# A change to a kernel

A Trainium2 kernel in raw Bass. Each change is traced through the code before it is run; then its result is given, and at the end why.

## The inputs

From the reference program:

~~~python
D_MODEL = 2048
BATCH = 1
SEQ = 256
DEPTH = 2
DEC_BATCH = 8
DEC_SEQ = 8
PAST_LEN = 2048
PAGE_SIZE = 128
HEAD_DIM = 64
A_DIM = D_MODEL // 4
B_DIM = D_MODEL // 4
C_DIM = D_MODEL // 2
A_HEADS = A_DIM // HEAD_DIM
B_HEADS = B_DIM // HEAD_DIM
C_Q_HEADS = C_DIM // HEAD_DIM
C_KV_HEADS = 2
C_GROUP = C_Q_HEADS // C_KV_HEADS
MIX_DIM = A_DIM + B_DIM + C_DIM
C_KV_DIM = C_KV_HEADS * HEAD_DIM
A_BRANCHES = ((128, 1), (512, 4), (2048, 16))
A_MAX_WINDOW = 2048
C_WINDOW = 128
BLOCK = 128
ROPE_THETA = 500000.0
ROPE_DIM = HEAD_DIM // 4
B_DECAY_LORA = 96
B_AAA_LORA = 96
B_GATE_LORA = 64
B_COLS = 3 * B_DIM + B_DECAY_LORA + B_AAA_LORA + B_GATE_LORA
IN_COLS = 3 * A_DIM + B_COLS + C_DIM + 2 * C_KV_DIM
IN_SPLITS = (A_DIM, 2 * A_DIM, 3 * A_DIM, 3 * A_DIM + B_COLS, 3 * A_DIM + B_COLS + C_DIM, 3 * A_DIM + B_COLS + C_DIM + C_KV_DIM)
B_SPLITS = (B_DIM, 2 * B_DIM, 3 * B_DIM, 3 * B_DIM + B_DECAY_LORA, 3 * B_DIM + B_DECAY_LORA + B_AAA_LORA)
~~~

The reference program's inputs, by name, type and shape:

~~~text
x_prompt: float32 [1, 256, 2048]
x_sample: float32 [8, 8, 2048]
cache_a_k: float32 [2, 8, 2048, 8, 64]
cache_a_v: float32 [2, 8, 2048, 8, 64]
cache_c_k: float32 [2, 8, 128, 2, 64]
cache_c_v: float32 [2, 8, 128, 2, 64]
state_b_wkv: float32 [2, 8, 8, 64, 64]
state_b_shift: float32 [2, 8, 1792]
g_mix: float32 [2, 2048]
w_in: float32 [2, 2048, 4608]
w_out: float32 [2, 2048, 2048]
b_mu: float32 [2, 1792]
b_w0: float32 [2, 512]
b_w2: float32 [2, 96, 512]
b_a0: float32 [2, 512]
b_a2: float32 [2, 96, 512]
b_g2: float32 [2, 64, 512]
b_k_k: float32 [2, 512]
b_k_a: float32 [2, 512]
b_r_k: float32 [2, 512]
b_lnx_w: float32 [2, 512]
b_lnx_b: float32 [2, 512]
c_sink: float32 [2, 2, 8]
g_ffn: float32 [2, 2048]
w_gate: float32 [2, 2048, 5632]
w_up: float32 [2, 2048, 5632]
w_down: float32 [2, 5632, 2048]
g_final: float32 [2048]
~~~

## The kernel

This version passes the check below. Parts that the changes do not touch are left out, as marked.

~~~python
import math
from contextlib import ExitStack
import numpy as np
import concourse.bass as bass
from concourse import mybir
ALU = mybir.AluOpType
ACT = mybir.ActivationFunctionType
AX_X = mybir.AxisListType.X
F32 = mybir.dt.float32
F32R = mybir.dt.float32r
P = 128
D = 2048
DEPTH = 2
SEQ = 256
NB = 8
TS = 8
NS = NB * TS
TOK = SEQ + NS
KT = D // P
HD = 64
DFF = 5632
FC = 11
NCH = DFF // P // FC
PAST = 2048
B_COLS = 1792
LORA_W, LORA_A, LORA_G = 96, 96, 64
SCALE = HD ** -0.5
NEG = -1.0e30
DECAY = -math.exp(-0.5)
GN_EPS = 64e-5
QA, KA, VA, BR, QC, KC, VC = 0, 4, 8, 12, 26, 34, 35
NP_TILES = 36
G_MIX, G_FFN, MU, W0, A0, KK, KA_, RK_, LNW, LNB, G_FIN, N_PAR = 0, 16, 32, 46, 50, 54, 58, 62, 66, 70, 74, 90
LEVELS = (2, 4, 8, 16, 32)
FFN = [("gu", 0)] + [x for c in range(1, NCH) for x in (("gu", c), ("down", c - 1))] + [("down", NCH - 1)]
def constants():
    parts, at = [], {}
    def put(name, a):
        a = np.asarray(a, np.float64).reshape(a.shape[0], -1)
        full = np.zeros((P, a.shape[1]))
        full[:a.shape[0]] = a
        at[name] = (sum(x.shape[1] for x in parts), a.shape[1])
        parts.append(full)
# ... lines 44 to 55 left out
    pos = np.concatenate([np.arange(SEQ), np.tile(PAST + np.arange(TS), NB)]).astype(np.float32)
# ... lines 57 to 64 left out
    def branches(dist):
        n = ((dist >= 0) & (dist <= 128)) * 1 + ((dist >= 0) & (dist <= 512) & (dist % 4 == 0)) * 1
        n = n + ((dist >= 0) & (dist <= 2048) & (dist % 16 == 0)) * 1
        return np.where(n > 0, np.log(np.maximum(n, 1)), NEG)
    def window(dist):
        return np.where((dist >= 0) & (dist <= 128), 0.0, NEG)
# ... lines 71 to 79 left out
    def own_of(seq, f):
        return np.where(seq == key[None, :] // TS, f(dist), NEG)
# ... lines 82 to 87 left out
    def pair(size):
        return ((s // (2 * size) == c // (2 * size)) & (s // size % 2 == 0) & (c // size % 2 == 1)) * 1.0
# ... lines 90 to 101 left out
    def __init__(self):
        self.n = {}
    def __call__(self, sem, by=1):
        self.n[id(sem)] = self.n.get(id(sem), 0) + by
        return self.n[id(sem)]
def segments():
    out, n = [], 0
    for l in range(DEPTH):
        for kind, c, blocks, kt, nd in (
            [("in", 0, 26, KT, 1), ("inq", 0, 8, KT, 2), ("inkv", 0, 2, KT, 1), ("out", 0, 16, KT, 3)]
            + [(kind, c, 2 * FC, KT, 1) if kind == "gu" else (kind, c, 16, FC, 1) for kind, c in FFN]
        ):
            out.append((l, kind, c, n, blocks, kt, nd))
            n += blocks
    return out
def build(nc, I, O, at):
    ctx = ExitStack()
    with ctx:
        base = [1152]
        def region(size):
            o = base[0]
            base[0] += size
            return o
        def place(name, shape, offset, dt=F32):
            return nc.alloc_sbuf_tensor_at(name, shape, dt, offset=offset)
        ncon = max(o + n for o, n in at.values())
        RX, RC, RP, RH, RW = region(20480), region(-(-ncon // 8) * 32), region(46080), region(40960), region(49152)
        RS, RM, RK = region(30720), region(1472), region(10240)
# ... lines 130 to 138 left out
        hh = place("hh", [P, KT, TOK], RH, F32R)
# ... lines 140 to 142 left out
        wh = [place(f"wh{i}", [P, KT, P], RW + 16384 + 8192 * i, F32R) for i in range(2)]
        wl = [place(f"wl{i}", [P, KT, P], RW + 32768 + 8192 * i, F32R) for i in range(2)]
# ... lines 145 to 170 left out
        kts_ = [kt_, place("kt1", [P, 512], RH + 15360)]
        S0P = place("S0P", [P, 4, P], RW + 40960)
        uu, tnv, nvs = (place(n, [P, 512], RW + 43008 + 2048 * i) for i, n in enumerate(("uu", "tnv", "nvs")))
        eA, eB, eR = (place(n, [P, 4, 2, P], RP + 20480 + 4096 * i) for i, n in enumerate(("eA", "eB", "eR")))
        mkb = [place(f"mk{i}", [P, NB * (P + TS) + HD], RP + 20480 + 4608 * i) for i in range(2)]
        mk = [m[:, 0:NB * P].rearrange("p (b c) -> p b c", b=NB) for m in mkb]
        mkd = [[m[:, j * HD:j * HD + NB * (P + TS)].rearrange("p (b c) -> p b c", b=NB) for j in range(2)] for m in mkb]
        pc = place("pc", [P, 4, 12], RP + 20480 + 12288)
        MT, WT, TT, ET, ZZ, NTm, RBm = (place(n, [P, 1024], RS + 4096 * i) for i, n in enumerate(
            ("MT", "WT", "TT", "ET", "ZZ", "NTm", "RBm")))
        tat = place("tat", [P, 512], RS + 28672)
        lora = [place(f"lora{i}", [P, 512], RS + 2048 * i) for i in range(4)]
        S0in = place("S0in", [P, NB, 4, P], RS + 8192)
        ux, vx = ([place(f"{n}{j}", [NS, 2, NB, HD], RS + (12288, 0)[j] + 4096 * i) for j in range(2)] for i, n in enumerate(("ux", "vx")))
        Sout = place("Sout", [P, NB, 4, HD], RP + 20480)
        SoutP = place("SoutP", [P, 4, HD], RP + 28672)
        stmp = place("stmp", [P, 512], RS + 20480)
        shr = place("shr", [126, P], RS + 30208)
        cK = [place(f"cK{i}", [P, 10, 512], RH if i == 0 else RW) for i in range(2)]
        cV = [place(f"cV{i}", [P, 10, 512], (RH if i == 0 else RW) + 20480) for i in range(2)]
        ktr = [place(f"ktr{i}", [P, 512], RW + 40960 + 2048 * i if i < 3 else RK + 2048 * (i - 3)) for i in range(8)]
        omC = place("omC", [P, 2, P], RW + 47104)
        q0 = RP + 20480
        qdA = [place(f"qdA{i}", [P, 4, 2, 64], q0 + 2048 * i) for i in range(2)]
        qdC = [place(f"qdC{i}", [P, 2, 2, 8, TS], q0 + 4096 + 1024 * i) for i in range(2)]
        ckc = [place(f"ckc{i}", [P, P], q0 + 6144 + 512 * i) for i in range(2)]
        cvc = [place(f"cvc{i}", [P, P], q0 + 7168 + 512 * i) for i in range(2)]
        ptC = place("ptC", [P, 2, 2, P], q0 + 8192)
        om = place("om", [P, 256], q0 + 10240)
        tk = [place(f"tk{i}", [P, 3, n], RS + o) for i, (n, o) in enumerate(((512, 0), (512, 6144), (256, 12288)))]
        ptA = place("ptA", [P, 11, P], RS)
        smA = [place(f"smA{i}", [P, 1344], RS + 15360 + 5376 * i) for i in range(2)]
# ... lines 203 to 205 left out
        qp = [place(f"qp{i}", [P, SEQ], RS + 23040 + 1024 * i) for i in range(4)]
        rt = place("rt", [P, 2, TOK], RH + 38400)
        nm = [place(f"nm{i}", [P, 2], RS + 29184 + 64 * i) for i in range(3)]
        sums = [place(f"sums{i}", [P, 2], RS + 29376 + 64 * i) for i in range(3)]
# ... lines 210 to 214 left out
        PS = ctx.enter_context(nc.psum_tensor("PS", [P, 8, 512], F32))
        def C(name, rows=P, cols=None):
            o, n = at[name]
            return con[0:rows, o:o + (cols or n)]
# ... lines 219 to 226 left out
        sem = {n: ctx.enter_context(nc.semaphore("s_" + n)) for n in names}
        segs = segments()
        block = ctx.enter_context(nc.Block())
        landed, count = {}, 0
        for (l, kind, c, n0, blocks, kts, nd) in segs:
            landed[n0] = count
            count += 16 * nd * (blocks // 2)
        def start_of(l, kind, c=0):
            return next(x[3] for x in segs if x[:3] == (l, kind, c))
        def seg(l, kind, c=0):
            return next(x for x in segs if x[:3] == (l, kind, c))
        layer_first = [start_of(l, "in") for l in range(DEPTH)]
        TURNS, GROUPS = 26, 7
        def group_of(g):
            return g // TURNS * GROUPS + min(g % TURNS // 4, GROUPS - 1)
        ROTATED = [slice(t, min(t + 2, end)) for t0, end in ((QA, VA), (QC, VC)) for t in range(t0, end, 2)]
        QUADS = ((0, 4), (4, 4), (8, 2))
        @block.sync
        def _(sp):
            want = Tally()
            outs = Tally()
            def load(j, l, kind, c, b):
                r = raw[j]
                inc = sem[f"w{j}"]
                if kind in ("in", "inkv"):
                    w = I["w_in"][l].rearrange("(k p) n -> p k n", p=P)
                    c0 = 0 if kind == "in" else KC * P
# ... lines 254 to 268 left out
            def load_gu(j, l, c, i):
                w = I["w_gate" if j == 0 else "w_up"][l].rearrange("(k p) n -> p k n", p=P)
                sp.dma_start(raw[j][:], w[:, :, bass.ds(i * P + c * FC * P, P)]).then_inc(sem[f"w{j}"], 16)
            def stream(l, kind, c=0):
                _, _, _, n0, blocks, kts, nd = seg(l, kind, c)
                def pair(i, first):
                    for j in range(2):
                        if not (first and n0 == 0):
                            sp.wait_ge(sem["wl"], 2 * i + (n0 + j - 1))
                        load_gu(j, l, c, i) if kind == "gu" else load(j, l, kind, c, 2 * i + j)
                pair(0, True)
                if blocks > 2:
                    with sp.Fori(1, blocks // 2) as i:
                        pair(i, False)
# ... lines 283 to 287 left out
            for l in range(DEPTH):
# ... lines 289 to 311 left out
                sp.dma_start(O["new_shift_sample"][l].rearrange("b (r c) -> (b r) c", c=P), shr[14:126, :]).then_inc(sem["out"], 16)
                sp.wait_ge(sem["Soc"], 9 * l + 9)
                for h2 in range(2):
                    for b in range(NB):
                        sp.dma_start(O["new_wkv_sample"][l, b].rearrange("(f h) i j -> h i f j", h=2)[h2],
                                     Sout[h2 * HD:(h2 + 1) * HD, b]).then_inc(sem["souts"], 16)
                    sp.dma_start(O["new_wkv_prompt"][l, 0].rearrange("(f h) i j -> h i f j", h=2)[h2],
                                 SoutP[h2 * HD:(h2 + 1) * HD]).then_inc(sem["souts"], 16)
                def cache(b, which, quad):
                    s = sem[f"c{which}{quad}"]
                    dst, small = (cK, ckc) if which == "K" else (cV, cvc)
                    rows = I["cache_a_" + which.lower()][l, b].rearrange("r h d -> r (h d)")
                    old = rows[0:1536].rearrange("(j g r) c -> j g r c", j=3, r=16)
                    new = rows[1536:2048].rearrange("(p r) c -> p r c", p=P)
                    for j in range(2 * quad, min(2 * quad + 2, 5)):
                        to = dst[b % 2][:, 2 * j:2 * j + 2, :]
                        if j < 3:
                            src = old[j, :, 0:8, :].rearrange("g (r i) c -> g r (i c)", i=2)
                            sp.dma_start(to.rearrange("p i c -> p (i c)"), src).then_inc(s, 16)
                        else:
                            sp.dma_start(to, new[:, 2 * j - 6:2 * j - 4, :]).then_inc(s, 16)
                    if quad == (2 if which == "K" else 0):
                        sp.dma_start(small[b % 2][:], I["cache_c_" + which.lower()][l, b].rearrange("r h d -> r (h d)")).then_inc(s, 16)
                sp.wait_ge(sem["rw"], l + 1)
                sp.wait_ge(sem["souts"], 16 * 18 * (l + 1))
                for which in "KV":
                    for quad in range(3):
                        cache(0, which, quad)
                        cache(1, which, quad)
                sp.wait_ge(sem["kvc"], 9 * (l + 1))
                sp.dma_start(snk[:], I["c_sink"][l].rearrange("k g -> (k g)").unsqueeze(1).unsqueeze(2).broadcast_to([16, TS, 1])).then_inc(sem["snk"], 16)
# ... lines 343 to 349 left out
                                  ("new_c_k_sample", tk[2][0:NS, 2, 0:P]), ("new_c_v_sample", tk[2][0:NS, 2, P:2 * P])):
                    sp.dma_start(O[name][l].rearrange("b t h d -> (b t) (h d)"), src).then_inc(sem["out"], 16)
                def next_keys(q):
                    for quad in range(3):
                        sp.wait_ge(sem["ktp"], TURNS * (4 * l + q - 1) + (8 * (quad + 1) if quad < 2 else TURNS))
                        cache(2 * q, "K", quad)
                        cache(2 * q + 1, "K", quad)
                def next_values(q):
                    for quad in range(3):
                        sp.wait_ge(sem["pvq"], 3 * (4 * l + q - 1) + quad + 1)
                        cache(2 * q, "V", quad)
                        cache(2 * q + 1, "V", quad)
                next_keys(1)
                next_keys(2)
                next_values(1)
                next_keys(3)
                next_values(2)
                next_values(3)
                sp.wait_ge(sem["out"], 16 * 12 * (l + 1))
                sp.wait_ge(sem["ktp"], TURNS * 4 * (l + 1))
                stream(l, "out")
                for kind, c in FFN:
                    stream(l, kind, c)
            for q in range(3):
                sp.wait_ge(sem["finc"], (5, 6, 6)[q])
                sp.wait_ge(sem["fina"], (5, 5, 6)[q])
                if q < 2:
                    sp.dma_start(O["y_prompt"][0, q * P:(q + 1) * P, :], yout[q][:]).then_inc(sem["fin"], 16)
                else:
# ... lines 379 to 383 left out
        def _(pool):
            def low_parts(n):
                for g in (1, 2):
                    pool.wait_ge(sem["hh"], 4 * (4 * (n // 2) + n % 2 * 3) + g + 1)
                    x = slice(4 * g, 4 * g + 4)
                    pool.tensor_tensor(hl[:, x], ht[g][:], hh[:, x].bitcast(F32), ALU.subtract).then_inc(sem["hlp"], 1)
            for l in range(DEPTH):
                if l:
# ... lines 392 to 395 left out
                low_parts(2 * l)
                pool.wait_ge(sem["xl"], l + 1)
                pool.memset(keep[:], 1.0).then_inc(sem["pool"], 1)
                pool.wait_ge(sem["pool"], 3 * l + 1)
# ... lines 400 to 404 left out
                pool.wait_ge(sem["pool"], 3 * l + 2)
                pool.tensor_tensor(xv, xv, pT[:, BR + 8:BR + 12], ALU.add).then_inc(sem["xs"], 1)
                pool.wait_ge(sem["cl"], l + 1)
                pool.tensor_tensor(dA[:], cl[:], lw[:], ALU.subtract).then_inc(sem["clr"], 1)
# ... lines 409 to 465 left out
                for q in range(NB // 2):
# ... lines 467 to 476 left out
                    a.then_inc(sem["qbd"], 1)
                pool.wait_ge(sem["hh"], 16 * l + 8)
                pool.wait_ge(sem["pvq"], 12 * (l + 1))
                for g, t0 in ((2, QC), (3, QC + 4)):
                    pool.tensor_tensor(hl[:, 4 * g:4 * g + 4, 0:SEQ], pT[:, t0:t0 + 4, 0:SEQ], hh[:, 4 * g:4 * g + 4, 0:SEQ].bitcast(F32), ALU.subtract).then_inc(sem["hpp"], 1)
                low_parts(2 * l + 1)
        @block.scalar
        def _(act):
            want = Tally()
            def take(name, by=1):
                act.wait_ge(sem[name], want(sem[name], by))
            def split(n0, i, j, kts, nd):
                act.wait_ge(sem[f"w{j}"], 16 * nd * i + (landed[n0] + 16 * nd))
                if not (n0 == 0 and isinstance(i, int) and i == 0):
                    act.wait_ge(sem["mm"], 2 * i + (n0 + j - 1))
                act.activation(wh[j][:, 0:kts], raw[j][:, 0:kts], ACT.Copy).then_inc(sem["wh"], 1)
            def stream(l, kind, c=0, ready=False, ahead=None):
                _, _, _, n0, blocks, kts, nd = seg(l, kind, c)
                if not ready:
                    split(n0, 0, 0, kts, nd)
                def pair(i, last):
                    split(n0, i, 1, kts, nd)
                    if kind == "gu":
                        act.wait_ge(sem["mm"], 2 * i + (n0 + 1))
                        act.activation(ge[:], PS[:, 0, 0:TOK], ACT.Exp, scale=-1.0).then_inc(sem["gexp"], 1)
                    if not last:
                        split(n0, i + 1, 0, kts, nd)
                    elif ahead:
                        _, _, _, m0, _, k2, d2 = seg(*ahead)
                        split(m0, 0, 0, k2, d2)
                if blocks > 2:
                    with act.Fori(0, blocks // 2 - 1) as i:
                        pair(i, False)
                pair(blocks // 2 - 1, True)
            def squares():
                for g in range(4):
                    act.activation(sq[:, 4 * g:4 * g + 4], xT[:, 4 * g:4 * g + 4], ACT.Square).then_inc(sem["sq"], 1)
            def root(x):
                take("vr")
                act.activation(x[:], x[:], ACT.Sqrt).then_inc(sem["sd"], 1)
            def hi_parts():
                root(rsb)
                for g in range(4):
                    take("ht")
                    act.activation(hh[:, 4 * g:4 * g + 4], ht[g % 3][:], ACT.Copy).then_inc(sem["hh"], 1)
            for q in range(12):
                take("xtr")
# ... lines 524 to 528 left out
            for l in range(DEPTH):
# ... lines 530 to 635 left out
                def key_tiles(q):
                    for t in range(TURNS):
                        if q == 1 and t in (4, 8):
                            exps(0, t == 4)
                        g = TURNS * (4 * l + q) + t
                        n = QUADS[t // 8][1] * P if t < 24 else P
                        take("ktp")
                        if g >= 8:
                            act.wait_ge(sem["sc"], group_of(g - 8) + 1)
                        act.activation(ktr[g % 8][:, 0:n], PS[:, 4 + g % 2, 0:n], ACT.Copy).then_inc(sem["ktc"], 1)
                def exps(q, first=None):
                    i = q % 2
                    if first in (None, True):
                        take("bnm")
                        act.activation(smA[i][:], smA[i][:], ACT.Exp, bias=snm[i][:, 0:1], accum_out=ssu[i][:, 0:1])
                    if first in (None, False):
                        for b2 in range(2):
                            act.activation(smC[i][:, b2], smC[i][:, b2], ACT.Exp, bias=snm[i][:, 1 + b2:2 + b2], accum_out=ssu[i][:, 1 + b2:2 + b2])
                        act.activation(ssk[i][:], snm[i][:, 1:3], ACT.Exp, bias=snk[:, 0:1]).then_inc(sem["bex"], 1)
                act.wait_ge(sem["snk"], 16 * (l + 1))
                key_tiles(0)
                for q in range(NB // 2):
# ... lines 658 to 661 left out
                    for r in range(4):
# ... lines 663 to 667 left out
                            act.activation(ptA[:, 8:10], bank[:, 0:2], ACT.Copy)
                            a = act.activation(ptA[0:NS, 10], bank[0:NS, 2], ACT.Copy)
                        else:
                            bank = PS[:, 7, :].rearrange("p (b k c) -> p b k c", b=2, k=2)
                            act.activation(ptC[:, :, 0], bank[:, :, 0], ACT.Copy)
                            a = act.activation(ptC[0:NS, :, 1], bank[0:NS, :, 1], ACT.Copy)
                        a.then_inc(sem["ptd"], 1)
                    if q < NB // 2 - 1:
                        exps(q + 1)
                act.wait_ge(sem["ktp"], TURNS * 4 * (l + 1))
                for g, t0 in enumerate((QA, BR, QC, QC + 4)):
                    act.activation(hh[:, 4 * g:4 * g + 4, 0:SEQ], pT[:, t0:t0 + 4, 0:SEQ], ACT.Copy).then_inc(sem["hh"], 1)
                act.wait_ge(sem["pvq"], 12 * (l + 1))
                _, _, _, n0, _, kts, nd = seg(l, "out")
                split(n0, 0, 0, kts, nd)
                act.wait_ge(sem["bo"], 4 * (l + 1))
                for g, t0 in enumerate((QA, BR, QC, QC + 4)):
                    act.activation(hh[:, 4 * g:4 * g + 4, SEQ:TOK], pT[:, t0:t0 + 4, SEQ:TOK], ACT.Copy).then_inc(sem["hh"], 1)
                stream(l, "out", ready=True, ahead=(l, *FFN[0]))
                hi_parts()
                for i, (kind, c) in enumerate(FFN):
                    stream(l, kind, c, ready=True, ahead=(l, *FFN[i + 1]) if i + 1 < len(FFN) else None)
            root(rsb)
            for q in range(1, 12, 2):
# ... lines 692 to 696 left out
        def _(dve):
            want = Tally()
            def take(name, by=1):
                dve.wait_ge(sem[name], want(sem[name], by))
            def done(ins, name="dve"):
                ins.then_inc(sem[name], 1)
                dve.wait_ge(sem[name], want(sem[name]))
            tt, ts, stt = dve.tensor_tensor, dve.tensor_scalar, dve.scalar_tensor_tensor
            def split(n, j, kts):
                dve.wait_ge(sem["wh"], n + 1)
                tt(wl[j][:, 0:kts], raw[j][:, 0:kts], wh[j][:, 0:kts].bitcast(F32), ALU.subtract).then_inc(sem["wl"], 1)
            def stream(l, kind, c=0, ready=False, ahead=None):
                _, _, _, n0, blocks, kts, nd = seg(l, kind, c)
                tile0 = {"in": 0, "inq": QC, "inkv": KC}.get(kind, 0)
                if not ready:
                    split(n0, 0, kts)
                if kind == "out":
                    dve.wait_ge(sem["hpp"], 2 * (l + 1))
                if kind == "out" or (kind, c) == FFN[-1]:
                    done(dve.memset(ssum[:], 0.0))
                def drain(i, j):
                    if kind in ("in", "inq", "inkv"):
                        dve.wait_ge(sem["mm"], 2 * i + (n0 + j + 1))
                        dve.tensor_copy(pT[:, bass.ds(2 * i + (tile0 + j), 1), :].rearrange("p o t -> p (o t)"), PS[:, j, 0:TOK]).then_inc(sem["ev"], 1)
                    elif kind in ("out", "down"):
                        dve.wait_ge(sem["mm"], 2 * i + (n0 + j + 1))
                        x = xT[:, bass.ds(2 * i + j, 1), :].rearrange("p o t -> p (o t)")
                        tt(x, x, PS[:, j, 0:TOK], ALU.add).then_inc(sem["ev"], 1)
                        if kind == "out" or c == NCH - 1:
                            m = 2 * KT * l + (KT if kind == "down" else 0)
                            dve.wait_ge(sem["ev"], 2 * i + (n0 + j + 1))
                            tt(ga[:], x, x, ALU.mult).then_inc(sem["sqd"], 1)
                            dve.wait_ge(sem["sqd"], 2 * i + (m + j + 1))
                            tt(ssum[:], ssum[:], ga[:], ALU.add).then_inc(sem["ssd"], 1)
                            dve.wait_ge(sem["ssd"], 2 * i + (m + j + 1))
                    elif j == 0:
                        pairs = (l * NCH + c) * FC
                        dve.wait_ge(sem["gexp"], i + (pairs + 1))
                        ts(gt[:], ge[:], 1.0, None, ALU.add).then_inc(sem["act"], 1)
                        dve.wait_ge(sem["act"], 5 * (i + pairs) + 1)
                        dve.reciprocal(gt[:], gt[:]).then_inc(sem["act"], 1)
                        dve.wait_ge(sem["act"], 5 * (i + pairs) + 2)
                        tt(gt[:], gt[:], PS[:, 0, 0:TOK], ALU.mult).then_inc(sem["ev"], 1)
                    else:
                        pairs = (l * NCH + c) * FC
                        dve.wait_ge(sem["mm"], 2 * i + (n0 + 2))
                        dve.wait_ge(sem["ev"], 2 * i + (n0 + 1))
                        hi = ah[c % 2][:, bass.ds(i, 1), :].rearrange("p o t -> p (o t)")
                        lo = al[c % 2][:, bass.ds(i, 1), :].rearrange("p o t -> p (o t)")
                        tt(hi, gt[:], PS[:, 1, 0:TOK], ALU.mult).then_inc(sem["act"], 1)
                        tt(ga[:], gt[:], PS[:, 1, 0:TOK], ALU.mult).then_inc(sem["ev"], 1)
                        dve.wait_ge(sem["act"], 5 * (i + pairs) + 3)
                        dve.wait_ge(sem["ev"], 2 * i + (n0 + 2))
                        tt(lo, ga[:], hi.bitcast(F32), ALU.subtract).then_inc(sem["act"], 2)
                def pair(i, last):
                    split(2 * i + (n0 + 1), 1, kts)
                    drain(i, 0)
                    if not last:
                        split(2 * i + (n0 + 2), 0, kts)
                    elif ahead:
                        _, _, _, m0, _, k2, _ = seg(*ahead)
                        split(m0, 0, k2)
                    drain(i, 1)
                if blocks > 2:
                    with dve.Fori(0, blocks // 2 - 1) as i:
                        pair(i, False)
                pair(blocks // 2 - 1, True)
                dve.wait_ge(sem["ev"], n0 + blocks)
            def rms(first=False):
                if first:
                    for g in range(4):
                        take("sq")
                        x = sq[:, 4 * g:4 * g + 4].rearrange("p k t -> p t k")
                        done(dve.tensor_reduce(ht[0][:, g], x, AX_X, ALU.add), "ssum")
                take("nmm")
                done(ts(rsb[:], PS[:, 2, 0:TOK], 1.0 / D, 1e-6, ALU.mult, ALU.add), "vr")
                take("sd")
                done(dve.reciprocal(rsb[:], rsb[:]))
            def norm(g0, n):
                rms(n == 0)
                def scaled(g):
                    for k in range(4):
                        a = stt(ht[g % 3][:, k], xT[:, 4 * g + k], par[:, g0 + 4 * g + k:g0 + 4 * g + k + 1], rsb[:], ALU.mult, ALU.mult)
                    done(a, "ht")
                def low(g, by):
                    take("hh", by)
                    done(tt(hl[:, 4 * g:4 * g + 4], ht[g % 3][:], hh[:, 4 * g:4 * g + 4].bitcast(F32), ALU.subtract), "hl")
# ... lines 784 to 789 left out
            def banks(b, nt):
                return PS[0:nt, b:b + 2, 0:4 * nt].rearrange("p b (h t) -> p b h t", h=4)
            def heads(x, nt):
                return x[0:nt, 0:8 * nt].rearrange("p (b h t) -> p b h t", b=2, h=4)
            def mask(name, nt):
                return C(name, nt, nt).unsqueeze(1).unsqueeze(1).broadcast_to([nt, 2, 4, nt])
            def halves():
                return [slice(0, HD), slice(HD, P)]
            zs = [0]
            def rotated(u):
                n = ROTATED[u].stop - ROTATED[u].start
                x, y = pT[:, ROTATED[u]], rt[:, 0:n]
                wide = lambda name: C(name).unsqueeze(1).broadcast_to([P, n, TOK])
                take("rot")
                tt(y, PS[:, 2:2 + n, 0:TOK] if u % 2 == 0 else PS[:, 5:5 + n, 0:TOK], wide("sin"), ALU.mult).then_inc(sem["rotc"], 1)
                done(tt(x, x, wide("cos"), ALU.mult))
                take("rotc")
                done(tt(x, x, y, ALU.add), "rope")
# ... lines 808 to 810 left out
                def difference(k0, k1):
                    x, p = xm[:, k0:k1], pB[:, k0:k1]
                    done(tt(x[:, :, 1:TOK], p[:, :, 0:TOK - 1], p[:, :, 1:TOK], ALU.subtract))
                    ts(x[:, :, 0:1], p[:, :, 0:1], -1.0, None, ALU.mult)
                    return tt(sam(x)[:, :, :, 0], shf[:, :, k0:k1].rearrange("p b k -> p k b"), sam(p)[:, :, :, 0], ALU.subtract)
# ... lines 816 to 885 left out
                    def corner(size, hf):
                        m = C(f"lev{size}", nt, nt).unsqueeze(1).broadcast_to([nt, 4, nt])
                        done(tt(quad(ET, hf), quad(MT, hf), m, ALU.mult), "et")
# ... lines 889 to 936 left out
                def expand(f):
                    for h2 in range(2):
                        cols = slice((2 * f + h2) * HD, (2 * f + h2 + 1) * HD)
                        a = tt(ux[f % 2][:, h2], uu[0:NS, cols].unsqueeze(1).broadcast_to([NS, NB, HD]), own, ALU.mult)
                    done(a, "ux")
# ... lines 942 to 966 left out
            def attention(l):
# ... lines 968 to 1001 left out
                def weighted(q):
                    i = q % 2
                    take("bex")
                    done(tt(ssu[i][:, 1:3], ssu[i][:, 1:3], ssk[i][:], ALU.add))
                    done(dve.reciprocal(ssu[i][:], ssu[i][:]))
                    take("pvq", 3)
                    v3 = lambda z: z.rearrange("p (h d) -> p h d", h=4)
                    stt(v3(om[:]), v3(PS[:, 6, 0:256]), ssu[i][:, 0:1], C("headof").unsqueeze(2).broadcast_to([P, 4, HD]), ALU.mult, ALU.mult)
                    for b2 in range(2):
                        a = stt(omC[:, b2], PS[:, 7, b2 * P:(b2 + 1) * P], ssu[i][:, 1 + b2:2 + b2], C("headones"), ALU.mult, ALU.mult)
                    done(a, "om")
                def outputs(q):
                    take("sel")
                    o = SEQ + 2 * TS * q
                    for hf in range(2):
                        dve.tensor_copy(pT[:, QA + 2 * hf:QA + 2 * hf + 2, o:o + 2 * TS],
                                        PS[:, 7, 256:320].rearrange("p (f h t) -> p h f t", f=2, h=2)[:, hf])
                    for b2 in range(2):
                        a = dve.tensor_copy(pT[:, QC:QC + 8, o + b2 * TS:o + b2 * TS + TS],
                                            PS[:, 7, 320 + 64 * b2:384 + 64 * b2].rearrange("p (i t) -> p i t", i=8))
                    done(a, "bo")
                scores(0)
                for q in range(NB // 2):
                    if q:
                        outputs(q - 1)
                    if q < NB // 2 - 1:
                        scores(q + 1)
                    weighted(q)
                dve.wait_ge(sem["oc"], 24 * (l + 1))
                take("hh", 4)
                for g, t0 in enumerate((QA, BR)):
                    tt(hl[:, 4 * g:4 * g + 4, 0:SEQ], pT[:, t0:t0 + 4, 0:SEQ], hh[:, 4 * g:4 * g + 4, 0:SEQ].bitcast(F32), ALU.subtract)
                outputs(NB // 2 - 1)
                split(start_of(l, "out"), 0, KT)
                for g, t0 in enumerate((QA, BR, QC, QC + 4)):
                    take("hh")
                    done(tt(hl[:, 4 * g:4 * g + 4, SEQ:TOK], pT[:, t0:t0 + 4, SEQ:TOK], hh[:, 4 * g:4 * g + 4, SEQ:TOK].bitcast(F32), ALU.subtract), "mix")
            dve.wait_ge(sem["con2"], 16)
            for l in range(DEPTH):
                take("part")
                dve.tensor_copy(par[:], PS[:, 6, 0:N_PAR])
                done(dve.tensor_copy(shf[:].rearrange("p b k -> p (b k)"), PS[:, 7, 0:NB * 14]))
                ts(npar[:], par[:, W0:W0 + 8], 0.5, None, ALU.mult)
                ts(kap[:, 0:4], par[:, KA_:KA_ + 4], 0.5, None, ALU.mult)
# ... lines 1046 to 1049 left out
                stream(l, "in", ahead=(l, "inq"))
                stream(l, "inq", ready=True, ahead=(l, "inkv"))
                stream(l, "inkv", ready=True)
                rwkv(l)
                attention(l)
# ... lines 1055 to 1069 left out
        def _(pe):
            want = Tally()
            def take(name, by=1):
                pe.wait_ge(sem[name], want(sem[name], by))
            rots = [0]
            mm = lambda out, lhsT, rhs, start=True, stop=True: pe.matmul(out, lhsT, rhs, start=start, stop=stop, skip_group_check=True)
            tr = lambda out, x: pe.transpose(out, x, con[0:x.shape[0], at["ident"][0]:at["ident"][0] + x.shape[0]])
            def stream(l, kind, c=0, inputs=0):
                _, _, _, n0, blocks, kts, nd = seg(l, kind, c)
                xh, xl = (ah[c % 2], al[c % 2]) if kind == "down" else (hh, hl)
                def pair(i, first):
                    for j in range(2):
                        pe.wait_ge(sem["wl"], 2 * i + (n0 + j + 1))
                        if not (first and n0 == 0):
                            pe.wait_ge(sem["ev"], 2 * i + (n0 + j - 1))
                        for k in range(kts):
                            if first and j == 0 and k % 4 == 0 and kind in ("in", "gu") and c == 0:
                                g = k // 4
                                pe.wait_ge(sem["hl" if g in (0, 3) else "hlp"], inputs + (1, 1, 2, 2)[g])
                            mm(PS[:, j, 0:TOK], wh[j][:, k], xh[:, k], k == 0, False)
                            mm(PS[:, j, 0:TOK], wh[j][:, k], xl[:, k], False, False)
                            a = mm(PS[:, j, 0:TOK], wl[j][:, k], xh[:, k], False, k == kts - 1)
                        a.then_inc(sem["mm"], 1)
                pair(0, True)
                if blocks > 2:
                    with pe.Fori(1, blocks // 2) as i:
                        pair(i, False)
            def token_sums(n):
                if n == 0:
                    pe.wait_ge(sem["con2"], 16)
                    for g in range(4):
                        take("ssum")
                        a = mm(PS[:, 2, 0:TOK], C("ones"), ht[0][:, g], g == 0, g == 3)
                else:
                    pe.wait_ge(sem["ssd"], KT * n)
                    a = mm(PS[:, 2, 0:TOK], C("ones"), ssum[:])
                a.then_inc(sem["nmm"], 1)
            def bank2(b, h, nt):
                return PS[0:nt, b + h // 4, (h % 4) * nt:(h % 4 + 1) * nt]
            def head(x, h, nt):
                return x[0:nt, h * nt:(h + 1) * nt]
            def rotate(u):
                if u % 9 >= 2:
                    pe.wait_ge(sem["rotc"], rots[0] - 1)
                for i, tile in enumerate(range(ROTATED[u].start, ROTATED[u].stop)):
                    a = mm(PS[:, (2, 5)[u % 2] + i, 0:TOK], C("rot"), pT[:, tile])
                a.then_inc(sem["rot"], 1)
                rots[0] += 1
            def rwkv(l):
                def few_sums(x, b, name):
                    for f in range(4):
                        a = mm(PS[32 * f:32 * f + 32, b, 0:TOK], C("headones")[:, HD - 16:HD + 16], x[:, f])
                    a.then_inc(sem[name], 1)
                def spread(x, b0, name):
                    for f in range(4):
                        r = slice(32 * f, 32 * f + 32)
                        a = mm(PS[:, b0 + f, 0:TOK], C("spread")[r], x[r])
                    a.then_inc(sem[name], 1)
                def head_sums(x, b0, name):
                    for f in range(4):
                        a = mm(PS[:, b0 + f, 0:TOK], C("headones"), x[:, f])
                    a.then_inc(sem[name], 1)
# ... lines 1132 to 1176 left out
                    def gram(b, x, y):
                        for f in range(4):
                            a = mm(PS[0:nt, b + f // 2, (f % 2) * 2 * nt:(f % 2 + 1) * 2 * nt], x[:, f, cols],
                                   y[:, f, :, 0:nt])
                        a.then_inc(sem["G"], 1)
# ... lines 1182 to 1292 left out
            def attention(l):
# ... lines 1294 to 1304 left out
                for u in range(24 + 3):
# ... lines 1306 to 1321 left out
                    if u >= 3:
# ... lines 1323 to 1326 left out
                        if v >= 2:
                            pe.wait_ge(sem["oc"], 24 * l + v - 1)
                        mm(PS[r, 4 + v % 2, 0:SEQ], vals[:, 0, :], ppt[v % 2][:, 0:SEQ], True, False)
                        mm(PS[r, 4 + v % 2, P:SEQ], vals[:, 1, :], ppt[v % 2][:, SEQ:384], False, True).then_inc(sem["O"], 1)
                pe.wait_ge(sem["oc"], 24 * (l + 1))
                def turn(q, t):
                    g = TURNS * (4 * l + q) + t
                    bank = PS[:, 4 + g % 2, :]
                    if t < 24:
                        quad, j = t // 8, t % 4
                        b2, f = j // 2, j % 2 * 2 + t // 4 % 2
                        if t % 8 == 0:
                            pe.wait_ge(sem[f"cK{quad}"], 64 * (4 * l + q + 1))
                    if t >= 2 or q:
                        pe.wait_ge(sem["ktc"], g - 1)
                    if t < 24:
                        k0, n = QUADS[quad]
                        for k in range(n):
                            a = tr(bank[:, k * P:(k + 1) * P], cK[b2][:, k0 + k, f * P:(f + 1) * P])
                    else:
                        a = tr(bank[:, 0:P], ckc[t - 24][:])
                    a.then_inc(sem["ktp"], 1)
                def score(q, group):
                    g0 = TURNS * (4 * l + q) + 4 * group
                    if group < 6:
                        quad, fi = group // 2, group % 2
                        n = QUADS[quad][1] * P
                        pe.wait_ge(sem["ktc"], g0 + 4)
                        for j in range(4):
                            b2, fh = j // 2, j % 2
                            a = mm(PS[32 * j:32 * j + 32, quad, 0:n], qdA[q % 2][:, 2 * fh + fi, b2, 32 * fh:32 * fh + 32],
                                   ktr[(g0 + j) % 8][:, 0:n], fi == 0, fi == 1)
# ... lines 1359 to 1380 left out
                def values(q):
                    pe.wait_ge(sem["bex"], 4 * l + q + 1)
                    x, y = smA[q % 2], smC[q % 2]
                    for r in range(4):
# ... lines 1385 to 1393 left out
                        else:
                            for b2 in range(2):
                                tr(bank[:, 2 * b2], y[:, b2, 0:P])
                                a = tr(bank[0:NS, 2 * b2 + 1], y[:, b2, P:192])
                        a.then_inc(sem["pt2"], 1)
                    pe.wait_ge(sem["ptd"], 4 * (4 * l + q) + 4)
                    for j in range(4):
                        mm(PS[32 * j:32 * j + 32, 6, 0:256], ptA[0:NS, 10, 32 * j:32 * j + 32],
                           tk[1][0:NS, 2, j % 2 * 256:j % 2 * 256 + 256], True, False)
                    for b2 in range(2):
                        mm(PS[:, 7, b2 * P:(b2 + 1) * P], ptC[0:NS, b2, 1], tk[2][0:NS, 2, P:2 * P], b2 == 0, False)
                    pe.wait_ge(sem["cV0"], 96 * (4 * l + q + 1))
                    for b2 in range(2):
                        mm(PS[:, 7, b2 * P:(b2 + 1) * P], ptC[:, b2, 0], cvc[b2][:], False, True)
                    for k in range(10):
                        if k in (4, 8):
                            pe.wait_ge(sem[f"cV{k // 4}"], 32 * (3 - k // 4) * (4 * l + q + 1))
                        for j in range(4):
                            a = mm(PS[32 * j:32 * j + 32, 6, 0:256], ptA[:, k, 32 * j:32 * j + 32],
                                   cV[j // 2][:, k, j % 2 * 256:j % 2 * 256 + 256], False, k == 9)
                        if k in (3, 7, 9):
                            a.then_inc(sem["pvq"], 1)
                def select(q):
                    take("om")
                    for f in range(2):
                        mm(PS[:, 7, 256 + 32 * f:288 + 32 * f], om[:, f * P:(f + 1) * P], C("selA"))
                    for b2 in range(2):
                        a = mm(PS[:, 7, 320 + 64 * b2:384 + 64 * b2], omC[:, b2], C("selC"))
                    a.then_inc(sem["sel"], 1)
                keys(0)
# ... lines 1424 to 1441 left out
            for l in range(DEPTH):
                pe.wait_ge(sem["par"], 16 * 13 * (l + 1))
                tr(PS[:, 6, 0:N_PAR], prow[:])
                tr(PS[:, 7, 0:NB * 14], srow[:]).then_inc(sem["part"], 1)
                token_sums(2 * l)
                stream(l, "in", inputs=4 * l)
                stream(l, "inq")
                stream(l, "inkv")
                pe.wait_ge(sem["ev"], start_of(l, "out"))
                rwkv(l)
                attention(l)
                pe.wait_ge(sem["mix"], 4 * l + 4)
                pe.wait_ge(sem["hpp"], 2 * (l + 1))
                stream(l, "out")
                token_sums(2 * l + 1)
                for i, (kind, c) in enumerate(FFN):
                    if kind == "down":
                        pe.wait_ge(sem["act"], 5 * FC * (l * NCH + c + 1))
                    stream(l, kind, c, inputs=0 if i else 4 * l + 2)
            token_sums(2 * DEPTH)
            for q in range(12):
                g, tau = divmod(q, 3)
# ... lines 1464 to 1470 left out
_OUTS = [
# ... lines 1472 to 1479 left out
def kernel(**inputs):
# ... lines 1481 to 1485 left out
    handles = {"con": nc.dram_tensor("in_con", con.shape, F32, kind="ExternalInput").ap()}
    for name, a in inputs.items():
        a = np.ascontiguousarray(a)
        arrays[f"in_{name}"] = a
        handles[name] = nc.dram_tensor(f"in_{name}", a.shape, mybir.dt.from_np(a.dtype), kind="ExternalInput").ap()
    outs = {n: nc.dram_tensor(f"out_{n}", s, F32, kind="ExternalOutput").ap() for n, s in _OUTS}
# ... lines 1492 to 1495 left out
~~~

## The check

Each version is built for the chip and then run in the instruction-level simulator with its race detector on. The run must end, and the outputs must be finite and agree with the reference within bounds. A version can fail by a data race, a semaphore race, a deadlock, NaN or inf, wrong values, a read of memory that it has not written, or a refusal by the build. The simulator fills memory that was never written with NaN and refuses most reads of bytes that still belong to an earlier tile.

## Change 1, to the kernel above

~~~diff
--- before.py
+++ after.py
@@ -186,8 +186,8 @@
         SoutP = place("SoutP", [P, 4, HD], RP + 28672)
         stmp = place("stmp", [P, 512], RS + 20480)
         shr = place("shr", [126, P], RS + 30208)
-        cK = [place(f"cK{i}", [P, 10, 512], RH if i == 0 else RW) for i in range(2)]
-        cV = [place(f"cV{i}", [P, 10, 512], (RH if i == 0 else RW) + 20480) for i in range(2)]
+        cV = [place(f"cV{i}", [P, 10, 512], RH if i == 0 else RW) for i in range(2)]
+        cK = [place(f"cK{i}", [P, 10, 512], (RH if i == 0 else RW) + 20480) for i in range(2)]
         ktr = [place(f"ktr{i}", [P, 512], RW + 40960 + 2048 * i if i < 3 else RK + 2048 * (i - 3)) for i in range(8)]
         omC = place("omC", [P, 2, P], RW + 47104)
         q0 = RP + 20480
@@ -241,6 +241,11 @@
             return g // TURNS * GROUPS + min(g % TURNS // 4, GROUPS - 1)
         ROTATED = [slice(t, min(t + 2, end)) for t0, end in ((QA, VA), (QC, VC)) for t in range(t0, end, 2)]
         QUADS = ((0, 4), (4, 4), (8, 2))
+        LASTQ = NB // 2 - 1
+        def values_in(l, q, quad):
+            per = (32 + 64 * LASTQ + 32 * (LASTQ + 1), 64 * (LASTQ + 1), 32 * (LASTQ + 2))[quad]
+            each = (96, 64, 32)[quad]
+            return per * l + (each * (q + 1) if q < LASTQ else per)
         @block.sync
         def _(sp):
             want = Tally()
@@ -319,7 +324,8 @@
                                  SoutP[h2 * HD:(h2 + 1) * HD]).then_inc(sem["souts"], 16)
                 def cache(b, which, quad):
                     s = sem[f"c{which}{quad}"]
-                    dst, small = (cK, ckc) if which == "K" else (cV, cvc)
+                    last = which == "V" and b // 2 == LASTQ
+                    dst, small = (cK, ckc) if which == "K" or last else (cV, cvc)
                     rows = I["cache_a_" + which.lower()][l, b].rearrange("r h d -> r (h d)")
                     old = rows[0:1536].rearrange("(j g r) c -> j g r c", j=3, r=16)
                     new = rows[1536:2048].rearrange("(p r) c -> p r c", p=P)
@@ -330,7 +336,7 @@
                             sp.dma_start(to.rearrange("p i c -> p (i c)"), src).then_inc(s, 16)
                         else:
                             sp.dma_start(to, new[:, 2 * j - 6:2 * j - 4, :]).then_inc(s, 16)
-                    if quad == (2 if which == "K" else 0):
+                    if quad == (2 if which == "K" or last else 0):
                         sp.dma_start(small[b % 2][:], I["cache_c_" + which.lower()][l, b].rearrange("r h d -> r (h d)")).then_inc(s, 16)
                 sp.wait_ge(sem["rw"], l + 1)
                 sp.wait_ge(sem["souts"], 16 * 18 * (l + 1))
@@ -356,7 +362,10 @@
                         cache(2 * q + 1, "K", quad)
                 def next_values(q):
                     for quad in range(3):
-                        sp.wait_ge(sem["pvq"], 3 * (4 * l + q - 1) + quad + 1)
+                        if q < LASTQ:
+                            sp.wait_ge(sem["pvq"], 3 * (4 * l + q - 1) + quad + 1)
+                        else:
+                            sp.wait_ge(sem["ktp"], TURNS * (4 * l + q) + (8 * (quad + 1) if quad < 2 else TURNS))
                         cache(2 * q, "V", quad)
                         cache(2 * q + 1, "V", quad)
                 next_keys(1)
@@ -366,7 +375,7 @@
                 next_values(2)
                 next_values(3)
                 sp.wait_ge(sem["out"], 16 * 12 * (l + 1))
-                sp.wait_ge(sem["ktp"], TURNS * 4 * (l + 1))
+                sp.wait_ge(sem["pvq"], 12 * l + 9)
                 stream(l, "out")
                 for kind, c in FFN:
                     stream(l, kind, c)
@@ -674,7 +683,7 @@
                         a.then_inc(sem["ptd"], 1)
                     if q < NB // 2 - 1:
                         exps(q + 1)
-                act.wait_ge(sem["ktp"], TURNS * 4 * (l + 1))
+                act.wait_ge(sem["pvq"], 12 * l + 9)
                 for g, t0 in enumerate((QA, BR, QC, QC + 4)):
                     act.activation(hh[:, 4 * g:4 * g + 4, 0:SEQ], pT[:, t0:t0 + 4, 0:SEQ], ACT.Copy).then_inc(sem["hh"], 1)
                 act.wait_ge(sem["pvq"], 12 * (l + 1))
@@ -1029,10 +1038,12 @@
                     weighted(q)
                 dve.wait_ge(sem["oc"], 24 * (l + 1))
                 take("hh", 4)
-                for g, t0 in enumerate((QA, BR)):
+                def low_prompt(g, t0):
                     tt(hl[:, 4 * g:4 * g + 4, 0:SEQ], pT[:, t0:t0 + 4, 0:SEQ], hh[:, 4 * g:4 * g + 4, 0:SEQ].bitcast(F32), ALU.subtract)
+                low_prompt(0, QA)
                 outputs(NB // 2 - 1)
                 split(start_of(l, "out"), 0, KT)
+                low_prompt(1, BR)
                 for g, t0 in enumerate((QA, BR, QC, QC + 4)):
                     take("hh")
                     done(tt(hl[:, 4 * g:4 * g + 4, SEQ:TOK], pT[:, t0:t0 + 4, SEQ:TOK], hh[:, 4 * g:4 * g + 4, SEQ:TOK].bitcast(F32), ALU.subtract), "mix")
@@ -1082,6 +1093,18 @@
                         pe.wait_ge(sem["wl"], 2 * i + (n0 + j + 1))
                         if not (first and n0 == 0):
                             pe.wait_ge(sem["ev"], 2 * i + (n0 + j - 1))
+                        if first and j == 0 and kind == "out":
+                            pe.wait_ge(sem["hh"], 16 * l + 12)
+                            for k in range(kts):
+                                mm(PS[:, j, 0:TOK], wh[j][:, k], xh[:, k], k == 0, False)
+                            for k in range(kts):
+                                mm(PS[:, j, 0:TOK], wl[j][:, k], xh[:, k], False, False)
+                            pe.wait_ge(sem["mix"], 4 * l + 4)
+                            pe.wait_ge(sem["hpp"], 2 * (l + 1))
+                            for k in range(kts):
+                                a = mm(PS[:, j, 0:TOK], wh[j][:, k], xl[:, k], False, k == kts - 1)
+                            a.then_inc(sem["mm"], 1)
+                            continue
                         for k in range(kts):
                             if first and j == 0 and k % 4 == 0 and kind in ("in", "gu") and c == 0:
                                 g = k // 4
@@ -1402,15 +1425,17 @@
                            tk[1][0:NS, 2, j % 2 * 256:j % 2 * 256 + 256], True, False)
                     for b2 in range(2):
                         mm(PS[:, 7, b2 * P:(b2 + 1) * P], ptC[0:NS, b2, 1], tk[2][0:NS, 2, P:2 * P], b2 == 0, False)
-                    pe.wait_ge(sem["cV0"], 96 * (4 * l + q + 1))
+                    old, small = (cV, cvc) if q < LASTQ else (cK, ckc)
+                    for quad in (0,) if q < LASTQ else (0, 2):
+                        pe.wait_ge(sem[f"cV{quad}"], values_in(l, q, quad))
                     for b2 in range(2):
-                        mm(PS[:, 7, b2 * P:(b2 + 1) * P], ptC[:, b2, 0], cvc[b2][:], False, True)
+                        mm(PS[:, 7, b2 * P:(b2 + 1) * P], ptC[:, b2, 0], small[b2][:], False, True)
                     for k in range(10):
                         if k in (4, 8):
-                            pe.wait_ge(sem[f"cV{k // 4}"], 32 * (3 - k // 4) * (4 * l + q + 1))
+                            pe.wait_ge(sem[f"cV{k // 4}"], values_in(l, q, k // 4))
                         for j in range(4):
                             a = mm(PS[32 * j:32 * j + 32, 6, 0:256], ptA[:, k, 32 * j:32 * j + 32],
-                                   cV[j // 2][:, k, j % 2 * 256:j % 2 * 256 + 256], False, k == 9)
+                                   old[j // 2][:, k, j % 2 * 256:j % 2 * 256 + 256], False, k == 9)
                         if k in (3, 7, 9):
                             a.then_inc(sem["pvq"], 1)
                 def select(q):
@@ -1450,8 +1475,6 @@
                 pe.wait_ge(sem["ev"], start_of(l, "out"))
                 rwkv(l)
                 attention(l)
-                pe.wait_ge(sem["mix"], 4 * l + 4)
-                pe.wait_ge(sem["hpp"], 2 * (l + 1))
                 stream(l, "out")
                 token_sums(2 * l + 1)
                 for i, (kind, c) in enumerate(FFN):
~~~

### Trace

1. Hunks in order.
 - `cV` moves to RH / RW, and `cK` to RH+20480 / RW+20480.
 - `values_in` gives wait counts for `cV0..2`.
 - `cache`: V loads with b // 2 == 3 go to `cK` and `ckc`, the small one with quad 2.
 - `next_values(3)` waits on `ktp` instead of `pvq`.
 - SP, before `stream(l, "out")`: `pvq` 12l+9 replaces `ktp`.
 - ACT, before the prompt `hh` copies: the same replacement.
 - DVE: the BR part of the prompt `hl` moves behind `outputs(3)` and `split`.
 - PE `stream`: the first block of "out" is split into three passes, with `hh`, `mix` and `hpp` waits inside.
 - PE `values`: reads `cK`/`ckc` for q = 3, with new counts.
 - PE: the `mix` and `hpp` waits before `stream(l, "out")` are removed.

2. Layout. `cK[i]` and `cV[i]` are 10*512*4 = 20480 bytes each. `hh` is 16*320*4 = 20480 bytes at RH, so it now covers `cV[0]` exactly. `wh` starts at RW+16384 and `wl` at RW+32768; `cV[1]` is RW..RW+20480 and `cK[1]` is RW+20480..RW+40960. `ktr` starts at RW+40960 and is untouched. The first loads of both caches sit behind `rw` l+1 and `souts` for both halves, so swapping halves needs no different gate. The placements of `hl` and `raw` are left out; total space does not change.

3. DMA counts. For q < 3, `cV0` gets (2+1) DMAs × 2 batches × 16 = 96, `cV1` 64, `cV2` 32. For q = 3 they are 64, 64 and (1+1)*2*16 = 64. Layer totals: 3*96+64 = 352, 256, 3*32+64 = 160. `values_in` gives per = 32+192+128 = 352, 64*4 = 256 and 32*5 = 160. At l=1, q=0 the waits are 448, 320, 192, as needed. The totals agree.

4. Does the q = 3 V load overwrite keys still in use? Quad 0 waits `ktp` 26(4l+3)+8, so turns 0..7 of q = 3 have been transposed; quad 1 waits for 16 turns and quad 2 for 26. `ckc` is read by turns 24 and 25, and is reloaded at quad 2. The bytes are free under `sp.wait_ge(sem["ktp"], TURNS * (4 * l + q) + ...)`.

5. The replaced gate also ordered something else. Formerly the q = 3 V load for a quad waited for `pvq` 3(4l+2)+quad+1, which PE raises only after it has passed its q = 2 wait on that quad's semaphore. Can the q = 3 increments now arrive before that wait? The PE order of `keys` and `values` is left out, so the order has to come from ACT and the waits inside `values`.
 - PE `values(2)` runs `pe.wait_ge(sem["ptd"], 4 * (4 * l + q) + 4)` before its `cV0` wait. At l=0 that is `ptd` ≥ 12, so ACT must have finished its r loop of q = 2.
 - ACT ends iteration q = 2 with `exps(3)`, which takes `bnm` for the q = 3 scores. Those scores need `ktr` tiles of q = 3, for example `pe.wait_ge(sem["ktc"], g0 + 4)`, copied by ACT in `key_tiles(3)`.
 - `key_tiles(3)` must therefore stand before `exps(3)`. After the r loop only `exps(q + 1)` is printed, so the natural place is the gap just before the r loop. The placement of `exps(0)` inside `key_tiles(1)` agrees: keys q+1 come before values q.
 - `key_tiles(3)` takes `ktp` once for each of 26 turns. So `ktp` reaches 26(4l+4) before the r loop of q = 2 and before `ptd` allows PE to its q = 2 `cV0` wait.

6. With numbers, l=0. SP issues `next_values(2)` after `pvq` 4, 5 and 6: `cV0` has 192 and 96 more are in flight. SP then goes straight to `next_values(3)` quad 0, waiting for `ktp` ≥ 86. Keys of q = 3 were requested earlier, in `next_keys(3)`, and their transposes do not depend on any V load of q = 2. When `ktp` reaches 86, SP issues four DMAs on `cV0`, worth 64. Nothing on SP, and nothing leading to `ktp`, has waited for the q = 2 V loads to land.
 PE later waits for `values_in(0, 2, 0)` = 288 = 192+96. In flight are 96 from q = 2 and 64 from q = 3. A value of 288 can be 32 of the first group plus all 64 of the second.

7. Could queue order save this? Both groups are issued by SP. The Trainium skill's DMA page states that completion is not FIFO per issuing engine, and that two DMAs in flight sharing one semaphore let a later one's engine completions fill the count of an earlier one. So the wait can be met by other increments than intended, and `cvc` or `cV` of q = 2 could be read before landing. `cV1` behaves alike: target 192, 64 from q = 2 and 64 from q = 3, the latter issued at `ktp` ≥ 94. `cV2` likewise: target 96, with 64 extra at `ktp` ≥ 104. Unlike `cV0`, nothing after PE's start of `values(2)` closes them either. This is followed to a failure.

8. Did the earlier code have this overlap? No. K loads of q wait for `ktp` of q−1 for the same quad, raised after PE passed the `cK{quad}` wait; V loads waited for `pvq`. The fault is new with the `else` branch.

9. SP and ACT gates. `pvq` 12l+9 follows the k = 9 matmuls of `values(2)`, the last reader of `cV` in the layer, since q = 3 reads `cK`. ACT's write of `hh` over `cV[0]` is ordered by it. `wh[0]` reaches into `cK[1]`, but its `split` stays behind `pvq` 12(l+1).

10. DVE writes `hl` before `outputs(3)`. Is `cK[0]` still read by `values(3)`? `weighted(3)` has done `take("pvq", 3)`, reaching 12(l+1). Pool also waits for `pvq` 12(l+1). No conflict. The BR subtraction still precedes the `mix` increments in DVE program order.

11. PE first "out" block. `hh` increments per layer are 4 for the input norm, 4 prompt, 4 sample and 4 for the FFN norm, so 16l+12 covers prompt and sample. The passes wh·xh and wl·xh need `wl` n0+1, waited for above. wh·xl follows `mix` 4l+4 and `hpp` 2(l+1). Start is k == 0 of pass one only and stop is the last k of pass three, all in bank 0. The `continue` leaves j = 1 to the normal path, behind the same waits in PE order. Nothing fails here.

12. Weighing. Counts, bytes and the new matmul order hold. The lost `pvq` gate lets q = 3 V transfers increment `cV0`, `cV1` and `cV2` while PE's q = 2 waits on them are still pending, with nothing ordering the groups. A detector should report a semaphore race in layer 0 at `values(2)`, ahead of any value comparison. Stale data is possible on some schedules, but the unordered increments are present on every one. The remaining doubt is the left-out order of `keys` and `values`, which step 5 pins from ACT.

Verdict before the run: it fails with a semaphore race (chance of passing: 10 in 100).

### Result

The version failed with a semaphore race.

~~~text
SemaphoreRace: PE (I-10497) waits for semaphore $109 s_cV0 >= 288, which can be met by SP (I-438) (incremented it to 208), SP (I-439) (incremented it to 224), SP (I-440) (incremented it to 240), SP (I-441) (incremented it to 256), SP (I-442) (incremented it to 272), SP (I-443) (incremented it to 288) and also by SP (I-442) (incremented it to 272), SP (I-443) (incremented it to 288), SP (I-453) (incremented it to 304), SP (I-454) (incremented it to 320), SP (I-455) (incremented it to 336), SP (I-456) (incremented it to 352): on hardware the wait may pass after either.
~~~

## Trying a fix

Step 6 found this: the 288 on `s_cV0` should be met by SP I-438 to I-443, but I-453 to I-456, two `cache` calls of `next_values(3)` quad 0, also count. The last V loads need a semaphore whose earlier waits `ktp` covers: `cK{quad}`. `cV1` and `cV2` share the slip.

~~~diff
--- before.py
+++ after.py
@@ -244,7 +244,7 @@
         LASTQ = NB // 2 - 1
         def values_in(l, q, quad):
-            per = (32 + 64 * LASTQ + 32 * (LASTQ + 1), 64 * (LASTQ + 1), 32 * (LASTQ + 2))[quad]
-            each = (96, 64, 32)[quad]
-            return per * l + (each * (q + 1) if q < LASTQ else per)
+            if q == LASTQ:
+                return sem[f"cK{quad}"], 64 * (LASTQ + 2) * (l + 1)
+            return sem[f"cV{quad}"], 32 * (3 - quad) * (LASTQ * l + q + 1)
         @block.sync
         def _(sp):
@@ -324,6 +324,6 @@
                                  SoutP[h2 * HD:(h2 + 1) * HD]).then_inc(sem["souts"], 16)
                 def cache(b, which, quad):
-                    s = sem[f"c{which}{quad}"]
                     last = which == "V" and b // 2 == LASTQ
+                    s = sem[f"cK{quad}" if last else f"c{which}{quad}"]
                     dst, small = (cK, ckc) if which == "K" or last else (cV, cvc)
                     rows = I["cache_a_" + which.lower()][l, b].rearrange("r h d -> r (h d)")
@@ -1360,5 +1360,5 @@
                         b2, f = j // 2, j % 2 * 2 + t // 4 % 2
                         if t % 8 == 0:
-                            pe.wait_ge(sem[f"cK{quad}"], 64 * (4 * l + q + 1))
+                            pe.wait_ge(sem[f"cK{quad}"], 64 * ((LASTQ + 2) * l + q + 1))
                     if t >= 2 or q:
                         pe.wait_ge(sem["ktc"], g - 1)
@@ -1428,10 +1428,10 @@
                     old, small = (cV, cvc) if q < LASTQ else (cK, ckc)
                     for quad in (0,) if q < LASTQ else (0, 2):
-                        pe.wait_ge(sem[f"cV{quad}"], values_in(l, q, quad))
+                        pe.wait_ge(*values_in(l, q, quad))
                     for b2 in range(2):
                         mm(PS[:, 7, b2 * P:(b2 + 1) * P], ptC[:, b2, 0], small[b2][:], False, True)
                     for k in range(10):
                         if k in (4, 8):
-                            pe.wait_ge(sem[f"cV{k // 4}"], values_in(l, q, k // 4))
+                            pe.wait_ge(*values_in(l, q, k // 4))
                         for j in range(4):
                             a = mm(PS[32 * j:32 * j + 32, 6, 0:256], ptA[:, k, 32 * j:32 * j + 32],
~~~

Each last V load follows the `ktp` raised after PE passed that quad's q = 3 key wait, so `cK{quad}` is safe to share. Every quad adds 64, giving 320 per layer; `cV` totals become 288, 192 and 96. The risks are a left-out `cK` wait with the old count and a layout or gate fault that the race hid. Passing is likely. Chance of passing: 85 in 100.

The patched version passed the check.

The run confirms that the patch cures the semaphore race, and it met no second fault; the patched version was not run on a chip. It adds no wait and gives up no part of the change: `next_values(3)` still waits on `ktp`. Left-out lines were not searched for `cK` counts, but the run reported no fault from an old one. The key count was tested only together with the V counts, so no hunk is proven alone.

## Why change 1 failed

The rule that decides the case is in the message and in the Trainium skill's DMA page: two DMAs in flight on one semaphore can fill each other's count, and completion is not FIFO per issuing engine. Before the change, the `pvq` wait in `next_values` held each q = 3 V load until PE had passed the q = 2 wait on that quad's semaphore. On a chip, `cvc` or `cV` could be read before its q = 2 data lands.

The trace in hindsight. The forecast before the run was right, and steps 5 to 7 decided it. Step 7 is false in "Unlike `cV0`, nothing after PE's start": `cV0` is no more closed than `cV1` or `cV2`, since by step 5 all 104 `ktp` increments precede the q = 2 `cV0` wait. Step 5 infers the left-out position of `key_tiles(q + 1)`; the message bears out the overlap but does not show that position. Step 10 assumes where `hl` lies, which is left out. The patched version keeps the layout, the moved gates and the split "out" block, and the simulator found no fault in them.

To carry over. When a DMA load's gate is moved from a consumer's progress to another event, check that the later load is ordered after the consumer's earlier wait on the same completion semaphore, or after the increments that this wait counts. Freed destination bytes need not show either, as here, where `cV{quad}` was waited on for another buffer than `cK`; if neither holds, the later load can fill the count of that wait.
